# A change to a kernel

A Trainium2 kernel in raw Bass. Each change is traced through the code before it is run; then its result is given, and at the end why.

## The inputs

From the reference program:

~~~python
D_MODEL = 1024
BATCH = 1
SEQ = 256
DEPTH = 2
HEAD_DIM = 64
SWA_Q_HEADS = 8
SWA_KV_HEADS = 2
SWA_G = SWA_Q_HEADS // SWA_KV_HEADS
DSA_Q_HEADS = 8
DSA_KV_HEADS = 1
DSA_G = DSA_Q_HEADS // DSA_KV_HEADS
IDX_HEADS = 8
IDX_DIM = 32
TOPK_MAX = 256
WINDOW = 128
BLOCK = 128
ROPE_THETA = 10000.0
PLE_DIM = 256
MIX_WIDTH = (SWA_Q_HEADS + DSA_Q_HEADS) * HEAD_DIM
D_FF = -(-(8 * D_MODEL) // (3 * 256)) * 256
DN_ALPHA = (2 * DEPTH) ** 0.25
DN_BETA = (8 * DEPTH) ** -0.25
LN_EPS = 1e-5
NEG = -1e30
IN_SIZES = (SWA_Q_HEADS * HEAD_DIM, SWA_KV_HEADS * HEAD_DIM, SWA_KV_HEADS * HEAD_DIM,
            DSA_Q_HEADS * HEAD_DIM, DSA_KV_HEADS * HEAD_DIM, DSA_KV_HEADS * HEAD_DIM,
            IDX_HEADS * IDX_DIM, IDX_DIM, IDX_HEADS)
IN_COLS = sum(IN_SIZES)
MEM_LEN = 256
MLA_HEADS = 8
MLA_NOPE = 64
MLA_ROPE = 32
MLA_V = 64
MLA_Q_RANK = 384
MLA_KV_RANK = 256
ROPE_BASE = 10000.0
NSA_HEADS = 8
NSA_KV_HEADS = 2
NSA_GROUP = NSA_HEADS // NSA_KV_HEADS
NSA_DH = 64
def setup_inputs(seed=0):
    out = dict(first_inputs(seed))
    for name, value in second_inputs(seed + 1).items():
        if name != "x":
            out[name + "_2"] = value
    return out
def setup_inputs(seed=0):
    import zlib
    import numpy as np
    out = dict(_drawn_inputs(seed))
    spreads = {}
    factors = {'attn_sinks': 8.0,
     'idx_k_g': 7.342,
     'idx_k_b': 8.0,
     'ln_in_g_2': 2.711,
     'ln_mem_g_2': 8.0,
     'ln_mem_b_2': 5.586,
     'mla_cq_g_2': 8.0,
     'mla_ckv_g_2': 8.0,
     'nsa_pe_k_2': 8.0,
     'nsa_w1_k_2': 3.11,
     'nsa_b1_k_2': 8.0,
     'nsa_w2_k_2': 3.294,
     'nsa_pe_v_2': 8.0,
     'nsa_b1_v_2': 8.0,
     'ffn_conv_b_2': 6.466}
    for name, (base, spread) in spreads.items():
        noise = np.random.default_rng([zlib.crc32(name.encode()), seed]).standard_normal(out[name].shape)
        drawn = base * np.exp(spread * noise) if base else spread * noise
        out[name] = __import__('jax').numpy.asarray(drawn.astype(out[name].dtype))
    for name, factor in factors.items():
        out[name] = (out[name] * factor).astype(out[name].dtype)
    return out
~~~

## The kernel

This version passes the check below. Parts that the changes do not touch are left out, as marked.

~~~python
from contextlib import ExitStack
import math
import numpy as np
import concourse.bass as bass
from concourse import mybir
F32 = mybir.dt.float32
F32R = mybir.dt.float32r
I32 = mybir.dt.int32
ALU = mybir.AluOpType
ACT = mybir.ActivationFunctionType
AX = mybir.AxisListType
P = 128
S = 256
NT = S // P
D = 1024
KD = D // P
L = 2
TC = 256
FF = 2816
FS = FF // TC
H = 8
DH = 64
LN_EPS = 1e-5
RMS_EPS = 1e-6
ALPHA = (2 * L) ** 0.25
MASKED = -1e31
NEG = -1e30
TAKEN = -3e38
TOPK = min(256, S // 4)
LOWEST = -3.4e38
QA, KA, VA, QB, KB, VB, QI, KI, WI, IN1 = 0, 512, 640, 768, 1280, 1344, 1408, 1664, 1696, 1704
IN1_GROUPS = ((KB, IN1), (QB, KB), (QA, 512), (512, QB))
CQ, CKV, KR, NQ, KC, KSL, VSL, KWN, VWN, GL, IN2 = 0, 384, 640, 672, 1184, 1440, 1568, 1696, 1824, 1952, 1976
IN2_GROUPS = ((0, 512), (512, 1024), (1024, 1536), (1536, IN2))
QR, KVR = 384, 256
XR = 2 * NT
NC = 15
MD = 96
KVW = 160
SLOTS1 = (1, 2, 3, 5, 7, 9)
# ... lines 41 to 48 stand in the diff
LAG_STEP = 6
NL = 5
NW = 3
SWA, DSA, SLC, WIN, MLA = "swa", "dsa", "slc", "win", "mla"
def constants():
    i = np.arange(P)[:, None]
    j = np.arange(S)[None, :]
    diag = (j - P) > i
    causal = np.where(diag, MASKED, 0.0)
    band = np.where(diag | ((j < P) & (j <= i)), MASKED, 0.0)
    slope = 2.0 ** -np.arange(1, H + 1)
    dist = P + i - j
    alibi = np.where(dist[:, None, :] < 0, MASKED, -slope[None, :, None] * dist[:, None, :] * DH ** 0.5)
    t = np.arange(NT)[None, :, None, None] * P + i[:, :, None, None]
    end = np.arange(NC + 1)[None, None, None, :] * 16 + 31
    ok = (end <= t) & (end < NC * 16 + 31)
    cmp = np.where(ok, -slope[None, None, :, None] * (t - end), NEG)
    valid = (np.arange(NT)[None, :] * P + i >= 31).astype(np.float64)
    inv = (10000.0 ** -(np.arange(32) / 32)).astype(np.float32)
    ang = (np.arange(S, dtype=np.float32)[:, None] * inv[None, ::2]).astype(np.float32)
    ang = ang.reshape(NT, P, 16).transpose(1, 0, 2).reshape(P, NT * 16)
    out = {
        "ident": np.eye(P), "causal": causal, "band": band, "alibi": alibi.reshape(P, H * S),
        "cmpbias": cmp.reshape(P, NT * H * (NC + 1)), "valid": valid,
        "inv": np.broadcast_to(inv, (P, 32)), "mcos": np.cos(ang), "msin": np.sin(ang),
    }
    return {k: np.ascontiguousarray(v, dtype=np.float32) for k, v in out.items()}
def down_steps(s):
    if s == FS:
        return [FS - 2, FS - 1]
    return [s - 1] if 1 <= s < LAG_STEP else [s - 2] if s > LAG_STEP else []
def plan_tiles(w):
    tiles = []
    geo = {}
    def rows(a):
        return a.rearrange("(k p) n -> p k n", p=P)
    def by_groups(block, name, l, a, groups):
        q = 0
        for g, (c0, c1) in enumerate(groups):
            pieces = 2 if c1 - c0 > TC else 1
            kt = KD // pieces
            for piece in range(pieces):
                key = (block, name, l, q)
                tiles.append((key, a[:, piece * kt:(piece + 1) * kt, c0:c1]))
                geo[key] = (g, piece * kt, piece == pieces - 1)
                q += 1
    halves = ((0, 512), (512, 1024))
    def ffn(block, l, gate, up, down):
        def gu(s):
            tiles.append(((block, "g", l, s), gate[:, :, s * TC:(s + 1) * TC]))
            tiles.append(((block, "u", l, s), up[:, :, s * TC:(s + 1) * TC]))
        def d(s):
            tiles.append(((block, "d", l, s), down[:, 2 * s:2 * s + 2, :]))
        for s in range(FS + 1):
            if s < FS:
                gu(s)
            for j in down_steps(s):
                d(j)
    def memory_tile(n):
        lm, k = n // 16, n // 2 % 8
        tiles.append(((2, "kv", lm, k), rows(w["xa_wkv_2"][lm])[:, :, k * TC:(k + 1) * TC]))
    def memory_tiles(block, l):
        for n in range(FIRST_HALF[block, l], FIRST_HALF[block, l] + len(SLOTS1), 2):
            memory_tile(n)
    for l in range(L):
        tiles.append(((1, "pp", l, 0), rows(w["w_pp"][l])))
        by_groups(1, "in", l, rows(w["w_in"][l]), IN1_GROUPS)
        memory_tiles(1, l)
# ... lines 117 to 121 left out
    for l in range(L):
# ... lines 123 to 131 left out
        for k in range(4):
            tiles.append(((2, "xq", l, k), rows(w["xa_wq_2"][l])[:, :, k * TC:(k + 1) * TC]))
        by_groups(2, "xo", l, rows(w["xa_wo_2"][l]), halves)
        if FFN_HALF[l] is not None:
# ... lines 136 to 149 left out
def plan_between(ti):
    behind = {(2, "in", 0, 2): BORDER_HALF}
    for l in range(L):
        behind[(2, "xq", l, 1)] = XQ_HALF[l]
        if FFN_HALF[l] is not None:
# ... lines 155 to 157 left out
    both = [(q, t) for q in range(head, n - tail) for t in range(NT)]
    return ([(q, t) for t in range(NT) for q in range(head)] + both +
            [(q, t) for t in range(NT) for q in range(n - tail, n)])
def plan_units():
# ... lines 162 to 166 left out
    chunk0, m = [], 0
    for _, _, _, t in units:
        for _ in range(2):
            chunk0.append(m)
            m += t + 1
    chunk0.append(m)
    return units, chunk0
# ... lines 174 to 177 left out
def build(nc, w, c, out):
# ... lines 179 to 209 left out
    slots = {1: SLOTS1, 2: SLOTS2}
    units, chunk0 = plan_units()
    def memory_slot(block, l, step):
        if step not in slots[block]:
            return None
        return FIRST_HALF[block, l] + slots[block].index(step)
# ... lines 216 to 220 left out
    with ExitStack() as ctx:
# ... lines 222 to 242 left out
        pt = sb("pt", [4, 512])
# ... lines 244 to 294 left out
        psa = ctx.enter_context(nc.psum_tensor("psa", [P, 4, 512], F32))
# ... lines 296 to 347 left out
        pt_done = sem("pt_done")
        pt_ready = sem("pt_ready")
        pv_done = sem("pv_done")
# ... lines 351 to 384 left out
        cmp_turned = sem("cmp_turned")
        cmp_pT = sem("cmp_pT")
# ... lines 387 to 416 left out
        ptok = pt[:, 0, :].rearrange("p (t d) -> p t d", t=NT)
        pT = [cblocks[:, 2048:2560].rearrange("p (k s) -> p k s", k=2), r3[:, 0:512].rearrange("p (k s) -> p k s", k=2)]
        between_stage = pt[:, 3, :].rearrange("p (b c) -> p b c", b=2)
        stage = [r1[:, 3584:4096].rearrange("p (b c) -> p b c", b=2), gb[:, 1, 512:1024].rearrange("p (b c) -> p b c", b=2)]
# ... lines 421 to 438 left out
        cx = pt[:, 1:3, :].rearrange("p a b -> p (a b)").rearrange("p (q s) -> p q s", q=4)
# ... lines 440 to 454 left out
        def place(buf, i):
# ... lines 456 to 458 left out
        def tile_flat(buf, i):
            ap = tiles[i][1]
            return place(buf, i)[:, 0:ap.shape[1] * ap.shape[2]]
# ... lines 462 to 478 left out
        def add_norm(key, g, b, place=gb):
            norms[key] = dict(n=len(norms) - (block_two in norms), g=g, b=b, place=place,
# ... lines 481 to 483 left out
        norms[(2, "mem", 0)] = dict(n=1, place=None)
# ... lines 485 to 518 left out
        kv_halves = nc.dram_tensor("kv_halves", (L * 8 * 2, P, TC), F32, kind="Internal").ap()
# ... lines 520 to 555 left out
        block = ctx.enter_context(nc.Block())
        @block.sync
        def _(sp):
# ... lines 559 to 562 left out
            def load_gb(key):
                x = norms[key]
                if x["place"] is gb2:
                    sp.wait_ge(x_ready, XR * (norms[(1, "1", 1)]["n"] + 1))
                elif x["n"]:
                    sp.wait_ge(x_ready, XR * max(z["n"] + 1 for z in norms.values() if z["place"] is gb and z["n"] < x["n"]))
                sp.dma_start(x["place"][:, 0, :], x["g"].partition_broadcast(P)).then_inc(gb_loaded, 16)
                sp.dma_start(x["place"][:, 1, :], x["b"].partition_broadcast(P)).then_inc(gb_loaded, 16)
            small = [(dst, src, params_loaded) for dst, src in param_dmas]
            small += [(dst, src, consts_loaded) for dst, src in const_dmas]
            for i in load_order:
                key = tiles[i][0]
                if i in gb_before and gb_before[i][0:2] == (2, "1"):
                    lx = gb_before[i][2]
                    sp.wait_ge(pv_done, 2 * (unit0(2, lx) + 6))
# ... lines 578 to 611 left out
                if i >= 3:
                    some = 10 if i < 5 else len(small)
                    for dst, src, arrived in small[0:some]:
                        sp.dma_start(dst, src).then_inc(arrived, 16)
# ... lines 616 to 620 left out
        def _(pe):
# ... lines 622 to 624 left out
            def product(o, lh, ll, rh, rl, first, last):
                pe.matmul(o, lh, rh, start=first, stop=False)
# ... lines 627 to 666 left out
            def by_features(key, bank, ah, al, ready=None):
                wh, wl = take(key)
                kt = wh.shape[1]
                for ch in range(TC // P):
                    for k in range(kt):
                        if ready is not None and ch == 0:
# ... lines 673 to 677 left out
            def by_features_wide(key, bank0, free, ready=None):
                wh, wl = take(key)
                for ch in range(TC // P):
# ... lines 681 to 683 left out
                    for k in range(KD):
                        if ready is not None and ch == 0:
# ... lines 686 to 693 left out
            def by_features_by_token(keys, ready, read, turns):
                views = [bank.rearrange("p (i s) -> p i s", i=2) for bank in (psw[:, b, :] for b in range(4))]
                for i, key in enumerate(keys):
                    pe.wait_ge(hi_ready, rank[ti[key]] + 1)
                    wh = tile_view("hi", ti[key])
                    if i:
                        read()
                    for ch in range(TC // P):
                        for k in range(KD):
                            turns_ready(ready, 0, k)
                            pe.matmul(views[2 * i + ch][:, :, 0:P], wh[:, k, ch * P:(ch + 1) * P],
                                      xboth[:, :, k, 0:P], start=k == 0, stop=False)
                turns()
                for i, key in enumerate(keys):
                    wh, wl = take(key)
                    for ch in range(TC // P):
                        cols = slice(ch * P, (ch + 1) * P)
                        for k in range(KD):
                            turns_ready(ready, 1, k)
                            pe.matmul(views[2 * i + ch][:, :, P:S], wh[:, k, cols], xboth[:, :, k, P:S],
                                      start=False, stop=False)
                            ins = pe.matmul(views[2 * i + ch][:, 0, :], wl[:, k, cols], xhi[:, k, :],
                                            start=False, stop=k == KD - 1)
                    ins.then_inc(tile_done, 1)
            def norm_turns(key, t, src=xtok, staged=None):
                for b in range(2):
                    if staged is not None:
                        pe.wait_ge(kv_staged, staged + b + 1)
                    pe.wait_ge(x_ready, XR * norms[key]["n"] + 2 * t + b + 1)
                    for kk in range(4):
                        k = 4 * b + kk
                        ins = pe.transpose(turned_bank(t, b)[:, kk, :], src[:, t, k * P:(k + 1) * P], ident[:])
                    ins.then_inc(mem_turned if key[1] == "mem" else act_turned, 1)
            def p_turns(l, bank):
                pe.wait_ge(p_loaded, 16 * (l + 1))
                for kk in range(2):
                    for t in range(NT):
                        ins = pe.transpose(psw[:, bank, kk * S + t * P:kk * S + (t + 1) * P],
                                           ptok[:, t, kk * P:(kk + 1) * P], ident[:])
                ins.then_inc(p_turned, 1)
            def memory_half(n, out=psa[:, 3, 0:TC]):
                key, half = (2, "kv", n // 16, n // 2 % 8), n % 2
                pe.wait_ge(*loaded(ti[key]))
                weight, piece = tile_view("raw", ti[key]), slice(half * P, (half + 1) * P)
                for k in range(KD):
                    if key[3] < 4:
                        ins = pe.matmul(out, weight[:, k, piece], memT[:, k, :], start=k == 0, stop=k == KD - 1)
                    else:
                        ins = pe.matmul(out, memT[:, k, piece], weight[:, k, :], start=k == 0, stop=k == KD - 1)
                ins.then_inc(tile_done if half else kv_part, 1)
            def half_in_step(n):
                if n:
                    pe.wait_ge(kv_staged, n)
                memory_half(n)
            def memory_between(n, banks):
                for half in range(2):
                    memory_half(n + half, banks[:, 2 + half, 0:TC])
            def attention(block, l, qT, kT, v, first_values=lambda t: None, filler=lambda step: None):
                first = 2 * unit0(block, l)
                count = 2 * sum(1 for x in units if x[0] == block and x[1] == l)
                for i in range(first, first + count + 3):
                    if i < first + count:
                        u, hf = divmod(i, 2)
                        kind, t = units[u][2:]
                        nk = (t + 1) * P
                        if i >= 2:
                            pe.wait_ge(smax_done, i - 1)
                        for b in range(2):
                            for a in range(2):
                                h = a * 4 + hf * 2 + b
# ... lines 764 to 775 stand in the diff
                        kind, t = units[u][2:]
                        if hf == 0 and kind != WIN:
                            if mix_part(kind, t):
                                pe.wait_ge(mix_ready, mix0(block, l) + mix_part(kind, t))
                            if kind == SLC:
                                first_values(t)
                        pe.wait_ge(pt_ready, chunk0[n + 1])
                        for a in range(2):
                            for kb in range(t + 1):
                                for b in range(2):
                                    q = (b * 2 + a) * (t + 1) + kb
                                    h = a * 4 + hf * 2 + b
                                    m = chunk0[n] + q // 4
                                    ins = pe.matmul(psa[64 * b:64 * b + DH, 2, (h // 2) * P:(h // 2 + 1) * P],
                                                    v(kind, h, kb), pt[:, m % 4, (q % 4) * P:(q % 4 + 1) * P],
                                                    start=kb == 0 and kind not in (SLC, WIN),
# ... lines 792 to 797 stand in the diff
                        kind, t = units[u][2:]
                        pe.wait_ge(prob_ready, n + 1)
                        blk = [(b, a, kb) for b in range(2) for a in range(2) for kb in range(t + 1)]
                        for q, (b, a, kb) in enumerate(blk):
                            h = a * 4 + hf * 2 + b
                            m = chunk0[n] + q // 4
                            if q % 4 == 0 and m >= 2:
                                pe.wait_ge(pt_ready, m - 1)
                            ins = pe.transpose(psa[:, m % 2, (q % 4) * P:(q % 4 + 1) * P],
# ... lines 807 to 814 stand in the diff
                    pe.wait_ge(hid_ready, g + 1)
                    wh, wl = take((block, "d", l, j))
                    col = slice(half * 512, (half + 1) * 512)
                    hh, hl = hidden(j)
                    for kk in range(2):
                        tok = slice(kk * S + t * P, kk * S + (t + 1) * P)
                        ins = product(psa[:, 2 * t + half, :], hh[:, tok], hl[:, tok],
                                      wh[:, kk, col], wl[:, kk, col], j == 0 and kk == 0, j == FS - 1 and kk == 1)
                    return ins
                for s in range(FS):
                    f = f0 + s
                    def gate_free(bank):
                        if s:
                            pe.wait_ge(ffn_summed, 2 * f - 1)
                        else:
                            first_free(bank)
                    def up_free(bank):
                        if s:
                            pe.wait_ge(ffn_summed, 2 * f)
                        else:
                            first_free(bank)
                    if s == 0 and turns is not None:
                        by_features_by_token([(block, "g", l, s), (block, "u", l, s)], norm_key,
                                             lambda: pe.wait_ge(xo_joined, l + 1), turns)
                    else:
                        by_features_wide((block, "g", l, s), 0, gate_free, norm_key if s == 0 else None)
                        by_features_wide((block, "u", l, s), 2, up_free)
                    if s == FS - 1:
                        behind_up()
                    for j in down_steps(s):
                        for t in range(NT):
                            for half in range(2):
                                ins = down(j, t, half)
                        ins.then_inc(tile_done, 1)
                for t in range(NT):
                    for half in range(2):
                        ins = down(FS - 2, t, half)
                    if t == 1:
                        ins.then_inc(tile_done, 1)
                    for half in range(2):
                        ins = down(FS - 1, t, half)
                        ins.then_inc(tile_done if t == 1 and half == 1 else part_done, 1)
            pe.wait_ge(ones_ready, 1)
            pe.wait_ge(gb_loaded, 32)
            for j in range(2):
                for half in range(2):
                    ins = pe.matmul((psa if j == 0 else psw)[:, 2 + half, :], ones[0:1, :],
                                    gb_row[:, j, half * 512:(half + 1) * 512], start=True, stop=True)
                    ins.then_inc(gb_spread, 1)
            pe.wait_ge(ident_loaded, 16)
            p_turns(0, 0)
            norm_turns((1, "in", 0), 0)
            for l in range(L):
                x_in = (1, "in", 0) if l == 0 else (1, "2", l - 1)
                pe.wait_ge(p_ready, l + 1)
                pe.wait_ge(*loaded(ti[(1, "pp", l, 0)]))
                weight = tile_view("raw", ti[(1, "pp", l, 0)])
                for t in range(NT):
                    if t and l:
                        norm_turns(x_in, 0)
                    for half in range(2):
                        for kk in range(2):
                            tok = slice(t * P, (t + 1) * P)
                            col = slice(half * 512, (half + 1) * 512)
                            ins = pe.matmul(psw[:, 2 * t + half, :], pT[l][:, kk, tok], weight[:, kk, col],
                                            start=kk == 0, stop=kk == 1)
                        ins.then_inc(tile_done if t and half else pp_part, 1)
                def head_turns(q):
# ... lines 883 to 959 left out
            for l in range(L):
                x_in = (2, "in", 0) if l == 0 else (2, "3", l - 1)
                if l == 0:
                    memory_half(BORDER_HALF, psw[:, 2, 0:TC])
                norm_turns(x_in, 0)
                def second_turns():
                    if l == 0:
                        memory_half(BORDER_HALF + 1, psw[:, 3, 0:TC])
# ... lines 968 to 989 left out
                for q in range(5):
# ... lines 991 to 996 left out
                    for kk in range(2):
                        for t in range(NT):
                            if q < 2:
                                src = nqp[:, t, (2 * q + kk) * P:(2 * q + kk + 1) * P]
                            elif q == 2:
                                c0 = (KSL, KWN)[kk]
                                src = proj2[:, t, c0:c0 + P]
                            else:
                                src = kdup[:, t, 2 * (q - 3) + kk, :, :].rearrange("p e d -> p (e d)")
                            ins = pe.transpose(psa[:, q % 4, kk * S + t * P:kk * S + (t + 1) * P], src, ident[:])
# ... lines 1007 to 1049 left out
                def compressed(step):
                    if step == 3:
                        pe.wait_ge(cmp_shifted, l + 1)
                    if step == CMP_STEPS[2] + 1:
                        pe.wait_ge(cmp_pT, l + 1)
                    if step == CMP_STEPS[0]:
# ... lines 1056 to 1065 left out
                    if step == CMP_STEPS[1]:
# ... lines 1067 to 1074 left out
                    if step == CMP_STEPS[2]:
                        pe.wait_ge(kv_staged, FIRST_HALF[2, l] + sum(x < CMP_STEPS[2] for x in SLOTS2))
# ... lines 1077 to 1102 left out
                pe.wait_ge(kv_staged, FIRST_HALF[2, l] + len(SLOTS2))
# ... lines 1104 to 1124 left out
                def cross_values(h):
                    pe.wait_ge(xpT_ready, 4 * l + h + 1)
                    for ch in range(2):
                        for m in range(2):
                            f = 2 * h + ch
                            ins = pe.matmul(psa[:, h, ch * S:(ch + 1) * S], xvt[:, m, f * P:(f + 1) * P],
                                            pt[:, h, m * S:(m + 1) * S], start=(m == 0), stop=(m == 1))
# ... lines 1132 to 1139 left out
                cross_values(0)
                cross_turns(2)
                cross_values(1)
                cross_turns(3)
                cross_values(2)
                cross_values(3)
                token_stage(2, "xo", l, 4, (2, "xa", l), 0, 3, lambda g, t: None,
                            {(3, 1): lambda: norm_turns((2, "2", l), 0)})
                if FFN_HALF[l] is not None:
                    memory_between(FFN_HALF[l], psa)
                ffn(2, l, FS * (L + l), (2, "2", l),
                    turns=lambda: norm_turns((2, "2", l), 1, staged=FFN_HALF[l]))
        @block.scalar
        def _(act):
            nxt = [0]
            def split(i):
                act.wait_ge(*loaded(i))
                if i not in extra and hi_room(i):
                    act.wait_ge(tile_done, hi_room(i))
                nc.scalar.activation(tile_flat("hi", i), tile_flat("raw", i), ACT.Copy).then_inc(hi_ready, 1)
            def serve(key):
                while nxt[0] < len(split_order) and hi_room(split_order[nxt[0]]) <= ti[key] + 1:
                    split(split_order[nxt[0]])
                    nxt[0] += 1
            def serve_extra(key):
                while nxt[0] <= rank[ti[key]]:
                    split(split_order[nxt[0]])
                    nxt[0] += 1
            def turned_hi(key, t, hi=xhi):
                for b in range(2):
                    act.wait_ge(act_turned, 4 * turn[key] + 2 * t + b + 1)
                    nc.scalar.activation(hi[:, 4 * b:4 * b + 4, t * P:(t + 1) * P], turned_bank(t, b),
                                         ACT.Copy).then_inc(act_hi, 1)
            def mixed_hi(key):
                for b in range(4):
                    act.wait_ge(act_turned, 4 * turn[key] + b + 1)
                    nc.scalar.activation(xhi[:, 2 * b:2 * b + 2, :], bank2(psa, b), ACT.Copy).then_inc(act_hi, 1)
            def evict(block, name, l, n, head, copy, before={}, behind={}):
                for q, t in passes(n, head, 0):
                    key = (block, name, l, q)
                    g, _, whole = geo[key]
                    if (q, t) in before:
                        before[(q, t)]()
                    if whole:
                        if t == 0:
                            act.wait_ge(part_done, part[(block, name, l, g)])
                        else:
                            act.wait_ge(tile_done, ti[key] + 1)
                        copy(g, t)
                    if t == 1:
                        serve(key)
                    if (q, t) in behind:
                        behind[(q, t)]()
            def around_norm(block, name, l, norm_key, by_features, extra_key, halves=None):
                serve_extra(extra_key)
                serve((block, name, l, 0))
                serve((block, name, l, 1))
                turned_hi(norm_key, 0)
                serve((block, name, l, 2))
                serve((block, name, l, 3))
                if halves is not None:
                    for half in range(2):
                        memory_store(halves + half, between_stage[:, half, :], psa[:, 2 + half, 0:TC])
                if by_features:
                    turned_hi(norm_key, 1)
            def ffn_low(block, l, s, i):
                act.wait_ge(tile_done, ti[(block, "gu"[i], l, s)] + 1)
                nc.scalar.activation(low_part[:, i], psw[:, 2 * i:2 * i + 2, S:2 * S], ACT.Copy).then_inc(low_out, 1)
# ... lines 1208 to 1214 stand in the diff
                    act.wait_ge(kv_part, n // 2 + 1)
# ... lines 1216 to 1221 stand in the diff
                first = 2 * unit0(block, l)
                count = 2 * sum(1 for x in units if x[0] == block and x[1] == l)
                for i in range(first, first + count + 3):
                    if i - 3 >= first and i % 2 == 0:
                        kind, t = units[(i - 3) // 2][2:]
                        if kind != SLC:
                            j = mix_part(kind, t)
                            act.wait_ge(pv_done, i - 2)
# ... lines 1230 to 1235 stand in the diff
                        nk = (t + 1) * P
                        act.wait_ge(smax_done, i + 1)
                        if kind == SWA:
                            hs = esink[:, u % 2, 1, :].rearrange("p (a q) -> p a q", a=2)[:, :, 2 * hf:2 * hf + 2]
                            nc.scalar.activation(hs, esink[:, u % 2, 0, :].rearrange(
                                "p (a q) -> p a q", a=2)[:, :, 2 * hf:2 * hf + 2], ACT.Exp)
                        for b in range(2):
                            for a in range(2):
                                h = a * 4 + hf * 2 + b
                                ins = nc.scalar.activation(soft[:, u % 2, h, 0:nk], soft[:, u % 2, h, 0:nk], ACT.Exp,
# ... lines 1246 to 1263 stand in the diff
                act.dma_start(dst, src).then_inc(angles_loaded, 16)
            for j in range(2):
                for half in range(2):
                    act.wait_ge(gb_spread, 2 * j + half + 1)
                    nc.scalar.activation(gb[:, j, half * 512:(half + 1) * 512], (psa if j == 0 else psw)[:, 2 + half, :],
                                         ACT.Copy).then_inc(gb_ready, 1)
            p_out(0, 0)
            turned_hi((1, "in", 0), 0)
            split(1)
            act.wait_ge(angles_ready, 1)
            nc.scalar.activation(angs[:, 4:6, :], angs[:, 4:6, :], ACT.Sin).then_inc(sines_ready, 1)
            for l in range(L):
                x_in = (1, "in", 0) if l == 0 else (1, "2", l - 1)
                for t in range(NT):
                    for half in range(2):
                        if t and half:
                            act.wait_ge(tile_done, ti[(1, "pp", l, 0)] + 1)
                        else:
                            act.wait_ge(pp_part, 3 * l + 2 * t + half + 1)
                        nc.scalar.activation(ple[:, t, half * 512:(half + 1) * 512], psw[:, 2 * t + half, :],
                                             ACT.Copy).then_inc(pp_ready, 1)
                    if t == 0 and l == 0:
                        split(2)
                        nxt[0] = 2
                    elif t == 0:
                        turned_hi(x_in, 0)
                serve((1, "pp", l, 0))
                def second_tokens():
                    turned_hi(x_in, 1)
                def heads_out(q):
                    act.wait_ge(heads_turned, 8 * l + q + 1)
                    grp = head_groups[q]
                    nb = len(grp)
                    nc.scalar.activation(headT[:, grp[0]:grp[0] + nb, :],
                                         bank2(psa if q < 2 else psw, q % 4)[:, 0:nb, :], ACT.Copy).then_inc(heads_ready, 1)
                def rectified(t):
                    nk = (t + 1) * P
                    act.wait_ge(iscores_done, NT * l + t + 1)
                    if t == 1:
                        act.wait_ge(icomb_done, NT * l + 1)
                    for j in range(4):
                        ins = nc.scalar.activation(relu[:, j:8:4, 0:nk], bank2(psa, j)[:, :, 0:nk], ACT.Relu)
                    ins.then_inc(relu_done, 1)
                def params_out():
                    if l == 0:
                        act.wait_ge(params_turned, 1)
                        for j, n in enumerate(param_rows):
                            ins = nc.scalar.activation(pcol[:, j, 0:n], psa[:, 2 + j // 4, (j % 4) * P:(j % 4) * P + n],
                                                       ACT.Copy)
                        ins.then_inc(params_ready, 1)
                def memory_out():
                    if l == 0:
                        act.wait_ge(params_ready, 1)
                        act.wait_ge(mem_turned, 2 * NT)
                        for k in range(KD):
                            nc.scalar.activation(memT[:, k, :].rearrange("p (t s) -> p t s", t=NT),
                                                 psa[:, k // 4:4:2, (k % 4) * P:(k % 4) * P + P], ACT.Identity,
                                                 bias=pcol[:, 0, mem_row + KD + k:mem_row + KD + k + 1],
                                                 scale=pcol[:, 0, mem_row + k:mem_row + k + 1]).then_inc(mem_ready, 1)
                def first_heads_out():
                    heads_out(0)
                    heads_out(1)
                def proj_out(g, t):
                    c0, c1 = IN1_GROUPS[g]
                    nc.scalar.activation(proj1[:, t, c0:c1], token_bank(g, t)[:, 0:c1 - c0],
                                         ACT.Copy).then_inc(proj_ready, 1)
                evict(1, "in", l, 7, 3, proj_out, {(1, 0): second_tokens},
                      {(2, 1): params_out, (3, 1): memory_out, (4, 1): first_heads_out, (5, 1): lambda: rectified(0)})
# ... lines 1332 to 1357 left out
            for l in range(L):
                x_in = (2, "in", 0) if l == 0 else (2, "3", l - 1)
                if l == 0:
                    memory_store(BORDER_HALF, between_stage[:, 0, :], psw[:, 2, 0:TC])
                    turned_hi(x_in, 0)
                def second_tokens():
                    if l == 0:
                        memory_store(BORDER_HALF + 1, between_stage[:, 1, :], psw[:, 3, 0:TC])
                    turned_hi(x_in, 1)
                def latent_out():
                    for b in range(3):
                        act.wait_ge(c_turned, 3 * l + b + 1)
                        for kk in range(2 if b < 2 else 1):
                            k = 2 * b + kk
                            row = cqg_row(l) + k if k < 3 else ckvg_row(l) + k - 3
                            ins = nc.scalar.activation(ctmp[:, k, :], psa[:, b, kk * S:(kk + 1) * S], ACT.Copy,
                                                       scale=pcol[:, 0, row:row + 1])
                        ins.then_inc(c_v, 1)
                def proj2_out(g, t):
                    c0, c1 = IN2_GROUPS[g]
                    nc.scalar.activation(proj2[:, t, c0:c1], token_bank(g, t)[:, 0:c1 - c0],
                                         ACT.Copy).then_inc(proj2_ready, 1)
# ... lines 1380 to 1382 left out
                for j in range(2):
                    act.wait_ge(tile_done, ti[(2, "uq", l, j)] + 1)
                    nc.scalar.activation(qm[:, :, j * 384:(j + 1) * 384], psw[:, 2 * j:2 * j + 2, 0:384],
                                         ACT.Copy).then_inc(qm_ready, 1)
                    serve((2, "uq", l, j))
                for q in range(5):
                    act.wait_ge(nsa_turned, 5 * l + q + 1)
                    if q < 3:
                        nc.scalar.activation(nsaT[:, 2 * q:2 * q + 2, :], bank2(psa, q), ACT.Copy).then_inc(nsa_ready, 1)
                    else:
                        i = 2 * (q - 3)
                        nc.scalar.activation(cx[0:64, i:i + 2, :], bank2(psa, q % 4)[0:64], ACT.Copy)
                        nc.scalar.activation(cx[64:128, i:i + 2, 0:S - 1], bank2(psa, q % 4)[64:128, :, 1:S],
                                             ACT.Copy).then_inc(nsa_ready, 1)
                act.wait_ge(tile_done, ti[(2, "ukv", l, 0)] + 1)
                for t in range(NT):
                    kv = psw[:, 2 * t:2 * t + 2, :].rearrange("p b (h c) -> p (b h) c", h=4)
                    nc.scalar.activation(kvm[:, t, :, 0:DH], kv[:, :, DH:P], ACT.Copy)
                    ins = nc.scalar.activation(kvm[:, t, :, DH:P], kv[:, :, 0:DH], ACT.Copy)
                ins.then_inc(kvm_ready, 1)
                serve((2, "ukv", l, 0))
                for b in range(4):
                    act.wait_ge(mla_turned, 8 * l + b + 1)
                    nc.scalar.activation(mqT[0:MD, 2 * b:2 * b + 2, :], bank2(psa, b)[0:MD], ACT.Copy).then_inc(mla_ready, 1)
                for i in range(2):
                    act.wait_ge(tile_done, ti[(2, "w1", l, i)] + 1)
                    nc.scalar.activation(hrow[0:2 * NC, i, :], psw[0:2 * NC, 2 + i, 0:P], ACT.Copy).then_inc(cmp_out, 1)
                for b in range(4):
                    act.wait_ge(mla_turned, 8 * l + b + 5)
                    nc.scalar.activation(mkT[0:MD, 2 * b:2 * b + 2, :], bank2(psa, b)[0:MD], ACT.Copy).then_inc(mla_ready, 1)
# ... lines 1413 to 1418 left out
                def compressed(step):
                    if step == CMP_STEPS[1] + 1:
# ... lines 1421 to 1423 left out
                    if step == CMP_STEPS[2]:
                        act.wait_ge(cmp_turned, l + 1)
                        nc.scalar.activation(pcT, psa[:, 3, :].rearrange("p (j q) -> p j q", j=4),
                                             ACT.Copy).then_inc(cmp_pT, 1)
# ... lines 1428 to 1437 left out
                def cross_turned(h):
# ... lines 1439 to 1442 left out
                    nc.scalar.activation(pt[:, h, :], psa[:, h, :], ACT.Copy).then_inc(xpT_ready, 1)
                for h in range(4):
                    act.wait_ge(tile_done, ti[(2, "xq", l, h)] + 1)
                    nc.scalar.activation(xqT[:, 2 * h:2 * h + 2, :], bank2(psw, h), ACT.Copy).then_inc(xq_ready, 1)
# ... lines 1447 to 1456 left out
                for s in range(FS + 1):
                    f = FS * (L + l) + s
                    if s < FS:
# ... lines 1460 to 1479 left out
                        nc.scalar.activation(hidden(s)[0], hidf, ACT.Copy).then_inc(hid_hi, 1)
# ... lines 1481 to 1491 left out
        def _(dve):
# ... lines 1493 to 1507 left out
            def norm(key, x, t, signal=True):
# ... lines 1509 to 1517 left out
                v.scalar_tensor_tensor(out=x[:, t, :], in0=x[:, t, :], scalar=meanvar[:, t, 0:1],
                                       in1=nm["place"][:, 0, :], op0=ALU.subtract, op1=ALU.mult)
# ... lines 1520 to 1522 left out
                for half in range(2):
                    h = slice(half * 512, (half + 1) * 512)
                    ins = v.scalar_tensor_tensor(out=x[:, t, h], in0=x[:, t, h], scalar=rstd[:, t:t + 1],
                                                 in1=nm["place"][:, 1, h], op0=ALU.mult, op1=ALU.add)
# ... lines 1527 to 1554 left out
            def attention(block, l, mask, scale, between=lambda step: None):
                first = 2 * unit0(block, l)
                count = 2 * sum(1 for x in units if x[0] == block and x[1] == l)
                for i in range(first, first + count + 3):
                    if i < first + count:
# ... lines 1560 to 1563 left out
                        if u >= 2:
                            dve.wait_ge(pt_done, chunk0[i - 3])
# ... lines 1566 to 1581 left out
                    if first <= i - 1 < first + count:
# ... lines 1583 to 1597 left out
                    if i < first + count:
                        between(i - first)
                    if i - 3 >= first and i % 2 == 0:
# ... lines 1601 to 1607 left out
                    if i - first in LO_STEPS[block]:
                        serve(memory_key(block, l, LO_STEPS[block].index(i - first)))
# ... lines 1610 to 1644 left out
            def ffn_norm(block, l, norm_key, join, next_key=None, turn_key=None, early=True):
# ... lines 1646 to 1655 left out
                def norms_of(t):
                    norm(norm_key, xtok, t, next_key is None)
                    if next_key is not None:
# ... lines 1659 to 1669 left out
                if turn_key is not None:
# ... lines 1671 to 1679 left out
            def angles():
# ... lines 1681 to 1697 left out
                for j in range(2):
                    src = angs[:, 0, :]
                    for cc in (c1, c2, c3):
                        v.scalar_tensor_tensor(out=angs[:, 4 + j, :], in0=angs[:, 1 + j, :], scalar=-cc, in1=src,
                                               op0=ALU.mult, op1=ALU.add)
                        src = angs[:, 4 + j, :]
# ... lines 1704 to 1894 left out
            for l in range(L):
                for k in range(8):
                    serve((2, "in", l, k))
                    if k == 3:
                        dve.wait_ge(proj2_ready, 8 * l + 4)
                        for j, (c0, n) in enumerate(((CQ, QR), (CKV, KVR))):
                            for t in range(NT):
                                src = proj2[:, t, c0:c0 + n]
                                v.tensor_tensor_reduce(out=mtmp[:, :, :].rearrange("p i c -> p (i c)")[:, 0:n], in0=src,
                                                       in1=src, scale=1.0 / n, scalar=RMS_EPS, op0=ALU.mult,
# ... lines 1905 to 1908 left out
                        for j, (c0, n) in enumerate(((CQ, QR), (CKV, KVR))):
                            for t in range(NT):
                                src = proj2[:, t, c0:c0 + n]
                                ins = v.tensor_scalar(src, src, rstdc[:, 2 * j + t:2 * j + t + 1], None, ALU.mult)
# ... lines 1913 to 1952 left out
                for i in range(2):
                    dve.wait_ge(nsa_ready, 5 * l + 4 + i)
                    dve.drain()
                    for gr in range(2):
                        for jh in range(2):
                            src = cx[:, 2 * i + gr, :].rearrange("p (n r) -> p r n", r=16)[:, 0:16:2, jh:jh + NC]
                            row = pe_row(l, i) + 8 * jh
                            ins = v.tensor_tensor(cf[i][:, 8 * jh:8 * jh + 8, gr, :], src,
# ... lines 1961 to 1973 left out
                def compressed(step):
                    if step == CMP_STEPS[0]:
# ... lines 1976 to 1981 left out
                    if step == CMP_STEPS[1]:
# ... lines 1983 to 1993 left out
                    if step == CMP_STEPS[2] - 1:
# ... lines 1995 to 2071 left out
        def _(pool):
# ... lines 2073 to 2080 left out
            def attention(block, l):
                first = 2 * unit0(block, l)
                count = 2 * sum(1 for x in units if x[0] == block and x[1] == l)
                for i in range(first, first + count):
# ... lines 2085 to 2095 left out
            for l in range(L):
                pool.wait_ge(ki_var, l + 1)
                g.tensor_tensor(rstd[:, 0:NT], vare[:, 0:NT], mhalf[:, 0:NT], ALU.pow).then_inc(ki_rstd, 1)
                t1 = pt[:, 1:3, :].rearrange("p a b -> p (a b)")[:, 0:640].rearrange("p (h d) -> p h d", h=10)
                t2 = pt[:, 2:4, :].rearrange("p a b -> p (a b)")[:, 384:1024].rearrange("p (h d) -> p h d", h=10)
# ... lines 2101 to 2160 left out
~~~

## The check

Each version is built for the chip and then run in the instruction-level simulator with its race detector on. The run must end, and the outputs must be finite and agree with the reference within bounds. A version can fail by a data race, a semaphore race, a deadlock, NaN or inf, wrong values, a read of memory that it has not written, or a refusal by the build. The simulator fills memory that was never written with NaN and refuses most reads of bytes that still belong to an earlier tile.

## Change 1, to the kernel above

~~~diff
--- before.py
+++ after.py
@@ -41,8 +41,8 @@
 SLOTS2 = (1, 3, 5, 9, 11, 13)
 FIRST_HALF = {(1, 0): 0, (1, 1): 6, (2, 0): 14, (2, 1): 24}
 BORDER_HALF = 12
-HI_STEPS = {1: (7, 8, 9), 2: (10, 11, 13)}
-LO_STEPS = {1: (8, 9, 10), 2: (12, 13, 14)}
+HI_STEPS = {1: (6, 8, 9), 2: (10, 12, 13)}
+LO_STEPS = {1: (7, 9, 10), 2: (11, 13, 14)}
 XQ_HALF = (20, 30)
 FFN_HALF = (22, None)
 CMP_STEPS = (0, 1, 4)
@@ -764,12 +764,12 @@
                                 ins = pe.matmul(psw[:, 2 * (i % 2) + a, b * S:b * S + nk],
                                                 qT(kind, h, t), kT(kind, h, nk), start=True, stop=True)
                         ins.then_inc(scores_done, 1)
-                    half_ahead = block == 2 and i - first == SLOTS2[0]
-                    if not half_ahead:
-                        filler(i - first)
                     half_now = memory_slot(block, l, i - first)
-                    if half_ahead:
+                    if half_now is not None and i % 2:
+                        if block == 2 and i - first == CMP_STEPS[2] + 1:
+                            filler(i - first)
                         half_in_step(half_now)
+                    if block == 1 or i - first != CMP_STEPS[2] + 1:
                         filler(i - first)
                     for n in (i - 4, i - 3) if i % 2 == 0 and i - 4 >= first else ():
                         u, hf = divmod(n, 2)
@@ -792,6 +792,8 @@
                                                     stop=kb == t and (kind not in (SLC, WIN) or
                                                                       (kind == WIN and hf == a == 1)))
                         ins.then_inc(pv_done, 1)
+                    if half_now is not None and i % 2 == 0:
+                        half_in_step(half_now)
                     if first <= i - 2 < first + count:
                         n = i - 2
                         u, hf = divmod(n, 2)
@@ -807,8 +809,6 @@
                                                soft[:, u % 2, h, kb * P:(kb + 1) * P], ident[:])
                             if q % 4 == 3:
                                 ins.then_inc(pt_done, 1)
-                    if not half_ahead and half_now is not None:
-                        half_in_step(half_now)
             def ffn(block, l, f0, norm_key, behind_up=lambda: None, first_free=lambda bank: None, turns=None):
                 def down(j, t, half):
                     g = f0 + j
@@ -1208,7 +1208,7 @@
             def p_out(l, bank):
                 act.wait_ge(p_turned, l + 1)
                 nc.scalar.activation(pT[l], bank2(psw, bank), ACT.Copy).then_inc(p_ready, 1)
-            def memory_store(n, place, src=psa[:, 3, 0:TC]):
+            def memory_store(n, place, src=psa[:, 3, 0:TC], send=True):
                 if n % 2:
                     act.wait_ge(tile_done, ti[(2, "kv", n // 16, n // 2 % 8)] + 1)
                 else:
@@ -1216,6 +1216,9 @@
                 if n >= 2:
                     act.wait_ge(kv_stored[n % 2], 16 * (n // 2))
                 nc.scalar.activation(place, src, ACT.Copy).then_inc(kv_staged, 1)
+                if send:
+                    memory_send(n, place)
+            def memory_send(n, place):
                 act.wait_ge(kv_staged, n + 1)
                 act.dma_start(kv_halves[n], place).then_inc(kv_stored[n % 2], 16)
             def attention(block, l, filler=lambda step: None):
@@ -1230,6 +1233,18 @@
                             nc.scalar.activation(xhi[:, 2 * j - 2 * t:2 * j - 2 * t + 4, t * P:(t + 1) * P],
                                                  psa[:, 2, :].rearrange("p (k s) -> p k s", k=4),
                                                  ACT.Copy).then_inc(mix_hi, 1)
+                    filler(i - first)
+                    if first <= i - 2 < first + count:
+                        n = i - 2
+                        for m in range(chunk0[n], chunk0[n + 1]):
+                            act.wait_ge(pt_done, m + 1)
+                            if m >= 4:
+                                owner = max(x for x in range(len(chunk0) - 1) if chunk0[x] <= m - 4)
+                                act.wait_ge(pv_done, owner + 1)
+                            nc.scalar.activation(pt[:, m % 4, :], psa[:, m % 2, :], ACT.Copy).then_inc(pt_ready, 1)
+                    half = memory_slot(block, l, i - first)
+                    if half is not None:
+                        memory_store(half, stage[block - 1][:, half % 2, :], send=False)
                     if i < first + count:
                         u, hf = divmod(i, 2)
                         kind, t = units[u][2:]
@@ -1246,18 +1261,8 @@
                                                            bias=nmx[:, u % 2, h:h + 1], scale=1.0,
                                                            accum_out=den[:, u % 2, h:h + 1])
                         ins.then_inc(exp_done, 1)
-                    filler(i - first)
-                    if first <= i - 2 < first + count:
-                        n = i - 2
-                        for m in range(chunk0[n], chunk0[n + 1]):
-                            act.wait_ge(pt_done, m + 1)
-                            if m >= 4:
-                                owner = max(x for x in range(len(chunk0) - 1) if chunk0[x] <= m - 4)
-                                act.wait_ge(pv_done, owner + 1)
-                            nc.scalar.activation(pt[:, m % 4, :], psa[:, m % 2, :], ACT.Copy).then_inc(pt_ready, 1)
-                    half = memory_slot(block, l, i - first)
                     if half is not None:
-                        memory_store(half, stage[block - 1][:, half % 2, :])
+                        memory_send(half, stage[block - 1][:, half % 2, :])
                     if i - first in HI_STEPS[block]:
                         serve(memory_key(block, l, HI_STEPS[block].index(i - first)))
             for dst, src in angle_dmas:
~~~

### Trace

1. Hunks in order.
 - `HI_STEPS`/`LO_STEPS`: ACT serves move 7→6 (block 1) and 11→12 (block 2). DVE serves move 8→7 and 12→11.
 - PE `attention`: odd-step halves (bank `psa[:, 3]`) move ahead of `filler`, except at block 2 step 5. The even-step half moves between the values and the transposes, and the old trailing call goes.
 - `memory_store` gains `send`, and `memory_send` holds the `kv_staged` wait and the DMA.
 - ACT `attention`: `filler`, the `pt` copies and the staging copy now precede Exp(i); the DMA follows it.

2. Step ranges. Block 2 has 12 chunks if `2 * (unit0(2, lx) + 6)` marks the last values, giving steps 0..14. `LO_STEPS` ending at 10 fits 8 chunks in block 1. `first` is even, so the parity of `i` is the parity of the step. `SLOTS2` is all odd. `SLOTS1` has one even entry, 2. Step 5 is in `SLOTS2`, so its `filler` is called exactly once; every other step calls it once through the second `if`. No half is lost.

3. Does PE overwrite `psa[:, 3]` before ACT has emptied it? `half_in_step(n)` keeps `pe.wait_ge(kv_staged, n)`. Block 1: half 0 at step 1, half 1 at step 2 (waits 1), half 2 at step 3 (waits 2), half 5 at step 9 (waits 5). ACT increments after its copy from that bank. The wait moved with the matmuls, so this holds.

4. The compressed probabilities share that bank in block 2. At step 4 PE waits `kv_staged` for `FIRST_HALF + 2`, the halves of steps 1 and 3. ACT turns the bank into `pcT` and increments `cmp_pT`. At step 5 the half would overwrite it, but the new branch runs `filler(5)` first, whose line is `pe.wait_ge(cmp_pT, l + 1)`. The exception matches the hazard.

5. Step 3 of block 2: the half now runs before `pe.wait_ge(cmp_shifted, l + 1)` and before the transposes with their `prob_ready` wait. Might the step 1 compressed product sit in bank 3? Its lines (1067 to 1074) are left out. In the old code, half 0 already entered `psa[:, 3]` at step 1 immediately before `filler(1)`, and ACT copied it out later. A write by `filler(1)` to that bank would need a `kv_staged` wait there. Nothing printed places that product in bank 3, so the point stays open without a shown fault.

6. Block 1 step 1: the half now precedes `filler(1)`. No transposes or values exist at step 1, so only waits inside the filler could be lost. `rectified` reads all four `psa` banks. The place of its t=1 call and the PE filler are left out. This is a residual risk only.

7. Is there a deadlock from Exp(i) behind the `pt` copies? Take i=6. ACT copies chunk 4 and needs `pt_done` from PE step 6. PE step 6 needs `smax_done` 5 for its scores, then values 2 and 3 with `pt_ready` through chunk 3, copied at ACT step 5. Then it needs `prob_ready` 5, given by GpSimd after DVE step 5, which waits `exp_done` 5, which is Exp(4). None needs Exp(6); DVE step 7 is its first consumer. At i=2: chunk 0 needs `prob_ready` 1, which needs Exp(0). At the last step there is no Exp. The graph is acyclic.

8. Slots of `pt`: for m>=4 ACT waits `pv_done` of the owner of m-4. A chunk owns at most two m values, so that owner is at most n-2 = i-4. For even i its values run at PE step i, ahead of the transposes. For odd i they ran at step i-1. The added even half between them (block 1 step 2) waits `kv_staged` from ACT step 1, beside its tile's load, which the half at step 1 already waited for. No cycle there.

9. Does moving Exp remove a wait that guarded a copy? Exp(i) carried `smax_done` i+1. The copy from `psa[:, m % 2]` still waits `pt_done` m+1. `stage[0]` in `r1` is first written at ACT step 1, after Exp(0) took `smax_done` first+1, which follows DVE work before attention. `pt` at step 2 waits on transposes gated by `prob_ready`; the printed reader of `cx` on DVE runs before attention. Exp works on `soft`, disjoint in name from `stage` and `pt`.

10. ACT fillers ahead of Exp. Filler 4 waits `cmp_turned`; PE filler 4 takes DVE's step 3 result, which sits behind Exp(2), already issued at ACT step 2. Filler 2 has unseen waits; DVE's step 1 `between` needs only Exp(0), and its step 2 needs Exp(1), issued in ACT step 1. Both are satisfied without Exp(i).

11. The DMA split: the staging copy waits `kv_stored[n % 2]` at `16 * (n // 2)`. Before half 5 of block 1 that is 32, from halves 1 and 3, sent in their own steps. `memory_send` keeps `act.wait_ge(kv_staged, n + 1)` before reading `place`, so the completed copy is ordered with the DMA. The next half of either parity is staged only in a later step, hence no overwrite. Other callers use `send=True`, giving the former order.

12. `tile_done` order: odd halves finish memory tiles at steps 2, 5, 9 in block 1 and 3, 9, 13 in block 2. They move only within a step. A filler at step 3 prints only a wait, and the remaining order of `kv` tiles is unchanged, so the counts `ti[key] + 1` keep their meaning.

13. Serves. Each DVE serve now follows its ACT serve by one step: 6/7, 8/9, 9/10 and 10/11, 12/13, 13/14. ACT step 6 may wait on tile 0 (done step 2). Block 2 step 12 may wait on tile 1 (done step 9), and step 13 on tile 2 (done step 13, before ACT's store). If a load waits on the low half made in DVE step 7, that DVE step needs Exp(6), which precedes ACT's serve 6, and PE scores 7, which need only `smax_done` from DVE step 5. Could delaying the block 2 serve from 11 to 12 starve PE's half at 11? Its tile's low split was already at DVE step 13, so that half could not have depended on it. The room rules on SP are left out.

14. Legality: ACT copies PSUM to SBUF in fp32, PE writes 256 fp32 columns inside one 2 KiB bank, and the DMA does not touch PSUM. The Trainium skill's PSUM page calls for ordering accesses by bank and quadrant; the `tile_done`/`kv_part` and `kv_staged` pairs do this for bank 3.

15. Weighing: the riskiest access is the block 2 half at step 5 into `psa[:, 3]`, closed by `filler(5)` with `cmp_pT`. The open points are the unseen fillers around step 3 and block 1 step 1, where a bank race would be the first failure. No printed line shows a failure, so a pass is expected.

Verdict before the run: it passes the check (chance of passing: 77 in 100).

### Result

The version passed the check. It also gave the right result on a Trainium2 chip.

## Why change 1 passed

A near version failed with a data race:

~~~text
PsumBankConflict: PSUM bank conflict (core 0): Activation READ(psa) and the earlier PE WRITE(psa) both use PSUM bank 7, partitions 0-31, and nothing orders them: the earlier instruction is PE instruction #3729 and engine Activation is only synchronized with PE instructions through #3715.
Prior Instruction I-5036 :  PE Matmult out=[dt.float32@psa_set+1536:[[2048, 128], [1, 256]]] in=[dt.float32@memT_set+256:[[2048, 128], [1, 256]], dt.float32@raw_set+256:[[10240, 128], [1, 128]]] start_tensor_calc=False stop_tensor_calc=False tile_size=(128, 128) tile_position=(0, 0) 
[cut]
~~~

From that version to this one:

~~~diff
--- before.py
+++ after.py
@@ -767,6 +767,9 @@
                     half_now = memory_slot(block, l, i - first)
                     if half_now is not None and i % 2:
+                        if block == 2 and i - first == CMP_STEPS[2] + 1:
+                            filler(i - first)
                         half_in_step(half_now)
-                    filler(i - first)
+                    if block == 1 or i - first != CMP_STEPS[2] + 1:
+                        filler(i - first)
                     for n in (i - 4, i - 3) if i % 2 == 0 and i - 4 >= first else ():
                         u, hf = divmod(n, 2)
~~~

The easiest break was the block 2 half at step 5. It writes `psa[:, 3]`, the bank that ACT reads at step 4 into `pcT`.

The half's own wait, `pe.wait_ge(kv_staged, n)`, asks for `FIRST_HALF + 2`. ACT reaches that count in its step 3, before the `pcT` copy, so it orders nothing against that read. Only `pe.wait_ge(cmp_pT, l + 1)` does, inside `filler` at step 5. The old code met it first because the half came last in the step. This version keeps that order by running `filler(5)` before `half_in_step`.

The near version lacked that branch and ran the half first. Its message names a PE Matmult into `psa_set+1536` (bank 3 of `psa`) with `memT` and `raw` operands, which is `memory_half`, against an ACT read of that bank. The message does not name the ACT instruction; it is likely the `pcT` copy, since the differing lines change nothing else at that step but the place of the `cmp_pT` wait.

The rule is in the message: two engines' accesses to one PSUM bank and partitions must be ordered. The PSUM page of the Trainium skill agrees, by bank and quadrant, and calls an actual overlap a hardware error.

The trace in hindsight. The forecast was right. Step 4 decided it: the exception for step 5 exists because `filler(5)` holds the `cmp_pT` wait, and step 15 ranks that access as the riskiest. The near version's race confirms it.

Step 1 is false in one corner: "odd-step halves (bank `psa[:, 3]`) move ahead of `filler`, except at block 2 step 5". The block 2 step 1 half was already ahead through `half_ahead`, as step 5 says.

Step 14 claims too much when it says that the `tile_done`/`kv_part` and `kv_staged` pairs order bank 3: they cover only the memory halves, and ACT's `pcT` read of that bank is ordered before the step 5 half by `cmp_pT` alone, as steps 4 and 15 say.

Steps 5, 6, 10, 12 and 13 rested partly on left-out fillers or load rules. The pass shows no fault there in the simulator, and the chip run gave right results. The recounted slots, owners and serve pairs agree with the code.

To carry over. When a write to a shared PSUM bank is moved within a step, find which wait covers the bank's last reader, including waits inside a callback. A counter that the other engine raises before that read does not cover it.
